# A change to a kernel

A Trainium2 kernel in raw Bass. Each change is traced through the code before it is run; then its result is given, and at the end why.

## The inputs

From the reference program:

~~~python
D_MODEL = 1024
BATCH = 1
SEQ = 512
DEPTH = 2
MEM_LEN = 256
GROUP_WIDTH = D_MODEL // 2
N_GROUPS = 4
MIX_WIDTH = N_GROUPS * GROUP_WIDTH
SWA_HEADS = 8
SWA_KV_HEADS = 2
SWA_HEAD_DIM = GROUP_WIDTH // SWA_HEADS
WINDOW = 128
REL_BUCKETS = 32
REL_MAX_DIST = 128
GDN_HEADS = 4
GDN_HEAD_DIM = GROUP_WIDTH // GDN_HEADS
GDN_CONV = 4
GDN_CHUNK = 64
MLA_HEADS = 4
MLA_NOPE_DIM = 128
MLA_ROPE_DIM = 64
MLA_V_DIM = GROUP_WIDTH // MLA_HEADS
MLA_Q_RANK = D_MODEL // 4
MLA_KV_RANK = D_MODEL // 8
ROPE_THETA = 10000.0
Q_BLOCK = 128
MEM_HEADS = 4
MEM_HEAD_DIM = GROUP_WIDTH // MEM_HEADS
RMS_EPS = 1e-6
NEG_INF = -1e30
IN_SPLITS = (
    SWA_HEADS * SWA_HEAD_DIM,
    SWA_KV_HEADS * SWA_HEAD_DIM,
    SWA_KV_HEADS * SWA_HEAD_DIM,
    GROUP_WIDTH,
    3 * GROUP_WIDTH,
    GDN_HEADS,
    GDN_HEADS,
    GROUP_WIDTH,
    MLA_Q_RANK,
    MLA_KV_RANK,
    MLA_ROPE_DIM,
    GROUP_WIDTH,
    MEM_HEADS * MEM_HEAD_DIM,
    GROUP_WIDTH,
)
D_IN = sum(IN_SPLITS)
~~~

The reference program's inputs, by name, type and shape:

~~~text
x: float32 [1, 512, 1024]
mem: float32 [1, 256, 1024]
positions: int32 [1, 512]
rel_bias: float32 [32, 8]
norm_pre: float32 [2, 1024]
norm_post: float32 [2, 1024]
w_in: float32 [2, 1024, 5320]
attn_sinks: float32 [2, 8]
gdn_conv_w: float32 [2, 4, 1536]
gdn_a_log: float32 [2, 4]
gdn_dt_bias: float32 [2, 4]
gdn_norm: float32 [2, 128]
mla_q_norm: float32 [2, 256]
mla_kv_norm: float32 [2, 128]
mla_w_uq: float32 [2, 256, 768]
mla_w_ukv: float32 [2, 128, 1024]
mem_norm: float32 [2, 1024]
mem_w_kv: float32 [2, 1024, 1024]
w_out: float32 [2, 2048, 1024]
~~~

## The kernel

This version passes the check below. Parts that the changes do not touch are left out, as marked.

~~~python
from contextlib import ExitStack
import itertools
import math
import numpy as np
import concourse.bass as bass
from concourse import mybir
F32 = mybir.dt.float32
F32R = mybir.dt.float32r
BF16 = mybir.dt.bfloat16
I32 = mybir.dt.int32
ALU = mybir.AluOpType
ACT = mybir.ActivationFunctionType
AX = mybir.AxisListType
P = 128
S, D, DEPTH, MEM = 512, 1024, 2, 256
T = S // P
KD = D // P
GW = D // 2
NH = 4
SWA_H, SWA_D = 8, 64
NOPE, ROPE = 128, 64
BUCKETS, MAX_DIST = 32, 128
CH = 64
# ... lines 24 to 27 left out
FB = 512
CONV = 4
OFF = {}
_at = 0
for _n, _w in (("a_q", 512), ("a_k", 128), ("a_v", 128), ("a_z", 512), ("b_q", 512), ("b_k", 512),
               ("b_v", 512), ("b_ab", 8), ("b_z", 512), ("c_q", 256), ("c_kv", 128), ("c_kr", 64),
               ("c_z", 512), ("d_q", 512), ("d_z", 512)):
    OFF[_n] = _at
    _at += _w
D_IN = _at
CONST_AT = {}
# ... lines 39 to 41 left out
    cols = []
# ... lines 43 to 59 left out
    half = BUCKETS // 2
# ... lines 61 to 65 left out
CONSTS = constants()
WC = KD * P
RAW_SLOTS, SPLIT_SLOTS = 4, 2
OUT_K = list(range(12, 16)) + list(range(4, 8)) + list(range(8, 12)) + list(range(0, 4))
MIX_SLOTS = 4
# ... lines 71 to 76 left out
GROUPS = [("D", h) for h in range(NH)] + [("C", h) for h in range(NH)] + [("A", blk) for blk in range(T)]
# ... lines 78 to 81 left out
LN_EXP = "natural_log_exp_and_others"
SCALE = {"D": float(P) ** -0.5, "C": float(NOPE + ROPE) ** -0.5, "A": 1.0}
def attention(units, fillers=()):
    steps, fillers = [], list(fillers)
    n = len(units)
    for i in range(n + 4):
# ... lines 88 to 95 left out
        if i >= 4:
            u = units[i - 4]
            if u == LAST_UNIT[GROUP_OF[u]]:
                steps.append(("pv", GROUP_OF[u]))
# ... lines 100 to 107 stand in the diff
STEPS += [("ab", 0), ("square", ("l2.", 0)), ("square", ("l2.", 1)), ("av", 0), ("ab_turn", 0), ("l2", 0),
          ("square", ("l2.", 2)), ("log_decay", 0), ("av_turn", 0), ("l2", 1), ("square", ("l2.", 3)),
          ("l2", 2), ("square", ("l2.", 4)), ("cum", 0), ("l2", 3)]
# ... lines 111 to 118 left out
for _n in range(S // CH):
    STEPS += [("state_v", _n)] + ([("gate", f"{'bc'[_n // 4]}_z.{_n % 4}")] if _n else []) + [("state_o", _n)]
STEPS += [("square", ("on", 0)), ("square", ("on", 1)), ("proj", "c_q.0"), ("delta_out", 0), ("square", ("on", 2)),
          ("proj", "c_q.1"), ("delta_out", 1), ("square", ("on", 3)), ("proj", "ckv"), ("delta_out", 2), ("square", ("c", 0)),
          ("proj", "ak"), ("delta_out", 3), ("square", ("c", 1)), ("rope", "k"), ("c_norm", 0), ("square", ("c", 2)),
          ("proj", "a_q.0"), ("c_norm", 1), ("proj", "a_q.1")]
# ... lines 125 to 135 stand in the diff
    for _c in {"proj": [_i], "gate": [_i], "mv": [f"mv.{_i}"], "av": ["av"], "ab": ["ab"], "out": [f"out.{_i}"],
               "rope": ["kr", "krs"] if _i == "k" else [],
# ... lines 138 to 143 stand in the diff
        "params": lambda: [("params", "A")],
        "xt": lambda: [(f"xt{i}.{kk}", "V") for kk in range(2)],
# ... lines 146 to 186 left out
    for kind, i in STEPS:
# ... lines 188 to 194 left out
        elif kind in ("l2", "qg", "delta_out", "c_norm"):
# ... lines 196 to 198 left out
TH_AT = {name: i for i, (name, _) in enumerate(TH)}
def sq_uses():
    uses = []
    for kind, i in STEPS:
# ... lines 203 to 207 left out
SQ_AT = {name: i for i, (name, _) in enumerate(SQ)}
N_PARAM_ROWS = KD + KD + 2 + 1 + 1 + 12 * CONV
PRE, MEMN, CQN, CKVN, GDNN, CONVW = 0, KD, 2 * KD, 2 * KD + 2, 2 * KD + 3, 2 * KD + 4
class Memory:
    def __init__(self, nc, ctx):
        def sb(name, shape, dt=F32):
            return ctx.enter_context(nc.sbuf_tensor(name, shape, dt))
        self.consts = sb("consts", [P, CONSTS.shape[1]])
        self.x = sb("x_rows", [P, T, D])
        self.h_hi = sb("h_hi", [P, KD, S], F32R)
        self.h_lo = sb("h_lo", [P, KD, S], F32R)
        self.w_raw = sb("w_raw", [P, RAW_SLOTS, WC])
        self.w_hi = sb("w_hi", [P, SPLIT_SLOTS, WC], F32R)
        self.w_lo = sb("w_lo", [P, SPLIT_SLOTS, WC], F32R)
        self.mix = sb("mix", [P, 16, S])
# ... lines 223 to 226 left out
        self.sq = sb("sq", [P, 2, S])
        self.prow = sb("param_rows", [N_PARAM_ROWS, P])
        self.pcol = sb("param_cols", [P, N_PARAM_ROWS])
# ... lines 230 to 235 stand in the diff
        n = int(np.prod(shape))
        v = self.arena[:, at:at + n]
        if len(shape) == 2:
            v = v.rearrange("p (a b) -> p a b", b=shape[1])
        elif len(shape) == 3:
            v = v.rearrange("p (a b c) -> p a b c", b=shape[1], c=shape[2])
        return v
    def const(self, name):
        at, n = CONST_AT[name]
# ... lines 245 to 255 stand in the diff
    SLAB = 64
    PER = 16
# ... lines 258 to 261 left out
    memT = m.mix[:, 8:12, :].rearrange("p k s -> p (k s)").rearrange("p (k c) -> p k c", k=KD)
    posi = hs[:, 0:512].bitcast(I32)
    posf = hs[:, 512:1024]
    wini = hs[:, 1024:1280].bitcast(I32)
    winf = hs[:, 1280:1536]
    ang, kk, red = hs[:, 1536:2048], hs[:, 2048:2560], hs[:, 2560:3072]
# ... lines 268 to 276 stand in the diff
        @block.sync
        def _(sp):
            sp.dma_start(m.consts[:, :], consts[:, :]).then_inc(s_const, 16)
            sp.dma_start(memr, mem[0].rearrange("(t p) d -> p t d", p=P)).then_inc(s_mem, 16)
# ... lines 281 to 302 stand in the diff
            n = 0
            for half in range(2):
                for g in range(1 - half, 4):
                    pool.wait_ge(s_free, first + last[(half, g)] + 1)
# ... lines 307 to 318 left out
        def _(act):
            act.wait_ge(s_mem, 16)
            for t in range(2):
                act.activation(junk, memr[:, t, :], ACT.Square, accum_out=ss[:, t:t + 1]).then_inc(s_stat, 1)
                act.wait_ge(s_stat, t + 1)
            act.wait_ge(s_const, 16)
            act.activation(lg, ss, ACT.Ln, scale=1.0 / D, bias=m.const("eps")).then_inc(s_stat, 1)
            act.wait_ge(s_stat, 3)
            act.activation(rs, lg, ACT.Exp, scale=-0.5).then_inc(s_mact, 1)
            act.wait_ge(s_trig, 1)
# ... lines 329 to 334 stand in the diff
            def link(ins):
                chain[0] += 1
                ins.then_inc(s_chain, 1)
                dve.wait_ge(s_chain, chain[0])
            dve.wait_ge(s_pos, 80)
# ... lines 340 to 350 left out
            def make_steps(sl):
# ... lines 352 to 354 left out
                lo = 32 if sl < 2 else 0
                for a in ((32, 64), (64, 128)) if lo else ((0, 128),):
                    ins = dve.scalar_tensor_tensor(
# ... lines 358 to 382 left out
            for t in range(2):
                dve.tensor_scalar(memr[:, t, :], memr[:, t, :], rs[:, t:t + 1], None, ALU.mult).then_inc(s_xs, 1)
            made = 1
            for i, task in enumerate(tasks):
                bank = m.ps[:, i % BANKS, :]
                if task[0] == "mem":
                    _, mt, kh = task
                    dve.wait_ge(s_fill, i + 1)
# ... lines 391 to 396 stand in the diff
                    made += 1
                dve.wait_ge(s_fill, i + 1)
                k0 = (sl % 2) * SLAB + part * PER
                dve.tensor_reduce(stage[:, 2 * g + sl // 2 - 1, :, k0:k0 + PER].rearrange("p h k -> p k h"),
                                  bank[:, 0:PER * 24].rearrange("p (k s h) -> p k h s", s=3, h=8),
                                  AX.X, ALU.add).then_inc(s_free, 1)
        @block.tensor
        def _(pe):
            pe.wait_ge(s_const, 16)
            for i, task in enumerate(tasks):
                bank = m.ps[:, i % BANKS, :]
                if i >= BANKS:
                    pe.wait_ge(s_free, i - BANKS + 1)
                if task[0] == "mem":
                    _, mt, kh = task
                    pe.wait_ge(s_xs, mt + 1)
                    for k in range(4):
                        last = pe.transpose(bank[:, k * P:(k + 1) * P], memr[:, mt, (4 * kh + k) * P:(4 * kh + k + 1) * P],
# ... lines 415 to 420 stand in the diff
                pe.wait_ge(s_steps, sl + 1)
                for k in range(PER):
                    last = pe.matmul(bank[:, 24 * k:24 * (k + 1)], steps[sl % 2][32 * g:32 * g + 32, part * PER + k, :],
# ... lines 424 to 438 stand in the diff
    dqT = m.view(9216, NH, S)
    ptD = m.view(11264, 2, 2, S)
# ... lines 441 to 460 left out
    uqr = m.mix[:, 3, :].rearrange("p (k b c) -> p k b c", k=2, b=2)
    ukv = m.arena[:, 13824:14848].rearrange("p (h c) -> p h c", h=NH)
# ... lines 463 to 474 stand in the diff
    gdiff, eg, ed, nbeg, vbs = (sm[:, 224 + 16 * i:240 + 16 * i] for i in range(5))
    gle = sm[:, 304:336].rearrange("p (t h c) -> p t h c", t=T, h=NH)
    ss2, lg2, rs2 = sm[:, 336:344], sm[:, 344:348], sm[:, 348:352]
    def th4(ap):
        return ap.rearrange("p (t h) -> p t h", t=T)
    def weights(name):
        return w[name][bass.ds(l, 1)]
    def done(name):
        who, n = freed(TASK_AT[name])
        return (s_act if who == "A" else s_dve), n
    def filled(name):
        return s_fill, TASK_AT[name] + 1
    def th_free(i):
        name, by = TH[i - 2]
        return done(name) if by == "bank" else used(name)
    def used(name):
        return s_thused, sum(by == "th" for _, by in TH[:TH_AT[name] + 1])
    def bank(name):
        return m.ps[:, TASK_AT[name] % BANKS, :]
# ... lines 494 to 498 left out
    def mix_ready(n):
# ... lines 500 to 502 left out
        return done({0: f"pv{len(GROUPS) - 1}", 2: f"pv{k - 4}", 3: f"pv{k - 12}"}[k // 4])
    def prob_of(u):
# ... lines 505 to 581 stand in the diff
                if kind == "solve_a":
                    lv, t = i
                    pool.wait_ge(*done(f"br{t}"))
                    if lv:
                        pool.wait_ge(*filled(f"p{(lv - 1, t)}"))
# ... lines 587 to 591 left out
        def _(pe):
            ident, ones = m.const("ident"), m.const("ones")
            def open_bank(name):
                i = TASK_AT[name]
                if i >= BANKS:
                    who, n = freed(i - BANKS)
                    pe.wait_ge(s_act if who == "A" else s_dve, n)
# ... lines 599 to 605 stand in the diff
                    pe.wait_ge(*before_lo)
                yield hi, other_lo
            def project(out, chunk, rhs_hi, rhs_lo, before_lo=None):
                n = 0
                for wt, rhs in passes(chunk, rhs_hi, rhs_lo, before_lo):
                    for k in range(KD):
                        last = pe.matmul(out, wt[:, k, :], rhs[:, k, :], start=(n == 0), stop=(n == 3 * KD - 1))
                        n += 1
                return last
# ... lines 615 to 621 stand in the diff
                    for kk in range(2):
                        b = open_bank(f"xt{i}.{kk}")
                        for k in range(4):
                            last = pe.transpose(b[:, k * P:(k + 1) * P], xs[:, i, (4 * kk + k) * P:(4 * kk + k + 1) * P], ident)
                        last.then_inc(s_fill, 1)
                elif kind in ("proj", "gate", "conv"):
# ... lines 628 to 635 stand in the diff
                elif kind == "mv":
                    if i == 0:
                        for mt in range(2):
# ... lines 639 to 645 stand in the diff
                            b = bank(f"mv{mt}")
                            pe.matmul(b, mem_hi[:, 2 * i + k, ms], hi[:, k, :], start=(i == 0 and k == 0), stop=False)
# ... lines 648 to 878 left out
                elif kind == "out":
                    if i == 0:
                        for t in range(T):
                            for n in range(2):
# ... lines 883 to 889 stand in the diff
                        for n in range(2):
                            b, c = bank(f"y{t}.{n}"), slice(n * FB, (n + 1) * FB)
# ... lines 892 to 899 left out
        def _(act):
            chain = [0]
            def link(ins):
                chain[0] += 1
                ins.then_inc(s_actc, 1)
                act.wait_ge(s_actc, chain[0])
            eps = m.const("eps")
            def tanh_half(src, name, first_wait):
                at = TH_AT[name]
# ... lines 909 to 927 left out
            def inv_root(task, name, scale):
                at = TH_AT[name]
# ... lines 930 to 934 left out
            def load_uq():
                act.dma_start(uq, weights("mla_w_uq").rearrange("a (k p) c -> p (a k) c", p=P)).then_inc(s_uq, 16)
                for k in range(2):
                    src = weights("mla_w_uq")[:, k * P:(k + 1) * P, :].rearrange("a p (h c) -> p (a h) c", h=NH)
                    swapped, plain = (x[:, k, :, :].rearrange("p b c -> p (b c)").rearrange("p (h c) -> p h c", h=NH) for x in (uqs, uqr))
                    for half in range(2):
                        c0 = NOPE + 32 * (1 - half)
                        act.dma_start(swapped[:, :, 32 * half:32 * half + 32], src[:, :, c0:c0 + 32]).then_inc(s_uq, 16)
                    act.dma_start(plain, src[:, :, NOPE:NOPE + ROPE]).then_inc(s_uq, 16)
                act.dma_start(ukv.rearrange("p h c -> p (h c)"), weights("mla_w_ukv").rearrange("a p c -> p (a c)")).then_inc(s_uq, 16)
            def load_bias(blk):
                lo = P if blk == 0 else 0
                act.dma_start(bias[:, blk % 2, :, lo:2 * P], bias_dram[blk, :, :, lo:2 * P]).then_inc(s_bias[blk % 2], 16)
            def copy(task, dst, src, scale=1.0):
                act.wait_ge(*filled(task))
# ... lines 950 to 972 stand in the diff
                    b = bank(f"proj {i}")
                    if group == "mk":
                        copy(f"proj {i}", mkT[:, j, :], b[:, 0:MEM])
                    else:
                        dst = {"d_q": dqT[:, j, :], "c_q": craw[:, min(j, 1), :], "ckv": craw[:, 2, :], "ak": akT,
# ... lines 978 to 1076 left out
                elif kind == "qg":
                    at = TH_AT[f"qg{i}"]
# ... lines 1079 to 1092 left out
                elif kind in ("qn", "kn", "cv"):
                    if (kind, i) == ("kn", 0):
                        act.wait_ge(s_mixB, NH)
                    dst = {"qn": qnT, "kn": knT, "cv": cvr}[kind][:, i, :]
# ... lines 1097 to 1122 stand in the diff
        def _(dve):
            chain = [0]
            def link(ins):
                chain[0] += 1
                ins.then_inc(s_dvec, 1)
                dve.wait_ge(s_dvec, chain[0])
            def th(name):
                at = TH_AT[name]
# ... lines 1131 to 1144 left out
            def l2_scale(j):
                t = th(f"l2{j}")
                dve.scalar_tensor_tensor(out=qkvT[:, j, :], in0=qkvT[:, j, :], scalar=0.5 * (float(P) ** -0.5 if j < 4 else 1.0),
                                         in1=t, op0=ALU.mult, op1=ALU.mult).then_inc(s_thused, 1)
            def delta_gate(h):
                t = th(f"delta_out{h}")
                dve.scalar_tensor_tensor(out=oT[:, h, :], in0=oT[:, h, :], scalar=col(GDNN), in1=t,
                                         op0=ALU.mult, op1=ALU.mult).then_inc(s_thused, 1)
                dve.wait_ge(*used(f"delta_out{h}"))
                dve.wait_ge(*done(f"gate b_z.{h}"))
# ... lines 1155 to 1171 stand in the diff
                                          over_free(m.pcol[:, PRE + 4 * kk:PRE + 4 * kk + 4]), ALU.mult).then_inc(s_dve, 1)
                elif kind == "h_split":
                    dve.wait_ge(*filled("mv1"))
                    for t in range(T):
                        tc = slice(t * P, (t + 1) * P)
                        dve.wait_ge(s_hhi, t + 1)
                        dve.tensor_tensor(m.h_lo[:, :, tc], hf[:, :, tc], m.h_hi[:, :, tc], ALU.subtract).then_inc(s_hlo, 1)
# ... lines 1179 to 1335 left out
                elif kind == "rope":
                    dst = krT if i == "k" else qrT[:, i, :]
# ... lines 1338 to 1340 left out
                    dve.tensor_tensor(prob_ca[:, 0, :], bank(f"ropes{i}"), m.sinT[:, :], ALU.mult).then_inc(s_dve, 1)
                    dve.wait_ge(*done(f"ropes{i}"))
                    dve.tensor_tensor(dst, dst, prob_ca[:, 0, :], ALU.add).then_inc(s_rope, 1)
                    dve.wait_ge(s_rope, ["k", 0, 1].index(i) + 1)
                elif kind == "mix_split":
                    dve.wait_ge(s_xhi, i + 1)
# ... lines 1347 to 1354 stand in the diff
                        for n in range(2):
                            c = slice(n * FB, (n + 1) * FB)
                            dve.scalar_tensor_tensor(out=ytmp[:, n, :], in0=bank(f"y{t}.{n}"), scalar=rs2[:, t:t + 1], in1=gpost[:, c],
                                                     op0=ALU.mult, op1=ALU.mult).then_inc(s_dve, 1)
                        for n in range(2):
# ... lines 1360 to 1374 stand in the diff
              "y_sum_ready", "y_rstd_ready"]
def program(nc, ins, out):
    with ExitStack() as ctx:
        m = Memory(nc, ctx)
        bias_dram = nc.dram_tensor("swa_bias", (T, P, SWA_H, 2 * P), F32, kind="Internal").ap()
        sems = [m._sem(n) for n in LAYER_SEMS]
        w = {n: ins[n] for n in ("norm_pre", "norm_post", "w_in", "attn_sinks", "gdn_conv_w", "gdn_a_log", "gdn_dt_bias",
# ... lines 1382 to 1388 stand in the diff
                @block.gpsimd
                def _(pool):
# ... lines 1391 to 1400 left out
def kernel(**inputs):
# ... lines 1402 to 1406 left out
    arrays, args = {}, {}
# ... lines 1408 to 1410 left out
        args[name] = nc.dram_tensor(f"in_{name}", a.shape, _mybir.dt.from_np(a.dtype), kind="ExternalInput").ap()
    arrays["in_consts"] = CONSTS
    args["consts"] = nc.dram_tensor("in_consts", CONSTS.shape, _mybir.dt.float32, kind="ExternalInput").ap()
# ... lines 1414 to 1417 left out
~~~

## The check

Each version is built for the chip and then run in the instruction-level simulator with its race detector on. The run must end, and the outputs must be finite and agree with the reference within bounds. A version can fail by a data race, a semaphore race, a deadlock, NaN or inf, wrong values, a read of memory that it has not written, or a refusal by the build. The simulator fills memory that was never written with NaN and refuses most reads of bytes that still belong to an earlier tile.

## Change 1, to the kernel above

~~~diff
--- before.py
+++ after.py
@@ -100,8 +100,7 @@
     return steps + fillers
 def mixed(*runs):
     return [x for row in itertools.zip_longest(*runs) for x in row if x is not None]
-STEPS = [("params", 0)]
-STEPS += mixed([("proj", f"mk.{h}") for h in range(NH)], [("xt", t) for t in range(T)])
+STEPS = mixed([("proj", f"mk.{h}") for h in range(NH)], [("xt", t) for t in range(T)])
 STEPS += [("mv", c) for c in range(NH)] + [("h_split", 0)]
 STEPS += [("proj", f"d_q.{h}") for h in range(NH)] + [("gate", f"d_z.{j}") for j in range(4)]
 STEPS += attention(range(0, 8), [("conv", j) for j in range(12)])
@@ -125,11 +124,12 @@
 STEPS += [("qn", h) for h in range(NH)] + [("kn", h) for h in range(NH)] + [("cv", t) for t in range(T)]
 STEPS += [("rope", 0), ("rope", 1)]
 STEPS += [("proj", f"a_q.{j}") for j in range(2, 4)] + [("gate", f"a_z.{j}") for j in range(4)]
+STEPS += [("params", 0)]
 STEPS += attention(range(8, 40))
 STEPS += [("mix_split", n) for n in range(MIX_SLOTS)]
 for _n in range(16):
-    STEPS += [("out", _n)] + ([("mix_split", _n + MIX_SLOTS)] if _n + MIX_SLOTS < 16 else [])
-STEPS += [("residual", 0)]
+    STEPS += [("out", _n)] + ([("mix_split", _n + MIX_SLOTS)] if _n + MIX_SLOTS < 16 else []) + ([("memory", 0)] if _n == 12 else [])
+STEPS += [("residual", t) for t in range(T + 2)]
 CHUNKS, CHUNK_USER = [], {}
 for _s in STEPS:
     _kind, _i = _s
@@ -138,6 +138,8 @@
                "conv": [f"b_{'qkv'[_i // 4 % 3]}.{_i % 4}"] if _kind == "conv" else []}.get(_kind, []):
         CHUNKS.append(_c)
         CHUNK_USER[_c] = _s
+CHUNK_USER["out.15"] = ("residual", 2)
+assert len(CHUNKS) % RAW_SLOTS == 0
 def tasks_of(step):
     kind, i = step
     return {
@@ -230,6 +232,10 @@
         self.stat = sb("stat", [P, 5, 2 * len(UNITS)])
         self.small = sb("small", [P, 352])
         self.arena = sb("arena", [P, 17920])
+        self.alog, self.dtb, self.sink = self.small[:, 12:16], self.small[:, 16:20], self.small[:, 20:28]
+        self.ss, self.lg, self.rstd = (self.small[:, 4 * i:4 * i + 4] for i in range(3))
+        self.mem_hi, self.mem_lo = (self.h_lo[:, 4 * i:4 * i + 4, :].rearrange("p k s -> p (k s)").rearrange(
+            "p (k c) -> p k c", k=KD) for i in range(2))
         self.ps = ctx.enter_context(nc.psum_tensor("ps", [P, BANKS, FB], F32))
         self._sem = lambda name: ctx.enter_context(nc.semaphore(name))
     def view(self, at, *shape):
@@ -245,11 +251,55 @@
         return self.consts[:, at:at + n]
 def heads(ap):
     return ap.rearrange("p (h c) -> p h c", h=NH)
-def prologue(nc, m, ctx, args, bias_dram, mem_dram):
+def pieces(w, l, name, slot):
+    def weights(src):
+        return w[src][bass.ds(l, 1)]
+    group, j = (name.split(".") + ["0"])[:2]
+    j = int(j)
+    n = 8 if name == "ab" else P
+    grid = slot[:, 0:KD * n].rearrange("p (k c) -> p k c", k=KD)
+    def cols(c0, n, at, src="w_in"):
+        return grid[:, :, at:at + n], weights(src)[:, :, c0:c0 + n].rearrange("a (k p) c -> p (a k) c", p=P)
+    if group == "mk":
+        return [cols(j * P, P, 0, "mem_w_kv")]
+    if group == "mv":
+        return [(slot.rearrange("p (k c) -> p k c", k=2),
+                 weights("mem_w_kv")[:, 2 * j * P:2 * (j + 1) * P, GW:2 * GW].rearrange("a (k p) c -> p (a k) c", p=P))]
+    if group == "ckv":
+        return [cols(OFF["c_kv"], P, 0)]
+    if group == "kr":
+        return [cols(OFF["c_kr"], ROPE, ROPE * i) for i in range(2)]
+    if group == "krs":
+        return [cols(OFF["c_kr"] + 32 * (1 - i % 2), 32, 32 * i) for i in range(4)]
+    if group in ("ak", "av", "ab"):
+        return [cols(OFF[{"ak": "a_k", "av": "a_v", "ab": "b_ab"}[group]], n, 0)]
+    if group in ("a_q", "a_z"):
+        return [cols(OFF[group] + 256 * half + 64 * j, 64, 64 * half) for half in range(2)]
+    if group == "out":
+        k = OUT_K[j]
+        if k < 4:
+            return [(slot[64 * half:64 * half + 64, :],
+                     weights("w_out")[:, 256 * half + 64 * k:256 * half + 64 * k + 64, :].rearrange("a p c -> (a p) c"))
+                    for half in range(2)]
+        return [(slot, weights("w_out")[:, k * P:(k + 1) * P, :].rearrange("a p c -> (a p) c"))]
+    return [cols(OFF[group] + j * P, P, 0)]
+def load_rows(eng, m, w, l, sem):
+    for name, at, n in (("norm_pre", PRE, KD), ("mem_norm", MEMN, KD), ("mla_q_norm", CQN, 2), ("mla_kv_norm", CKVN, 1),
+                        ("gdn_norm", GDNN, 1)):
+        eng.dma_start(m.prow[at:at + n, :], w[name][bass.ds(l, 1)].rearrange("a (k p) -> (a k) p", p=P)).then_inc(sem, 16)
+    eng.dma_start(m.prow[CONVW:CONVW + 12 * CONV, :],
+                  w["gdn_conv_w"][bass.ds(l, 1)].rearrange("a t (j p) -> (a t j) p", p=P)).then_inc(sem, 16)
+def load_scalars(eng, m, w, l, sem):
+    for dst, name in ((m.alog, "gdn_a_log"), (m.dtb, "gdn_dt_bias"), (m.sink, "attn_sinks")):
+        eng.dma_start(dst, w[name][bass.ds(l, 1)].partition_broadcast(P).rearrange("p a c -> p (a c)")).then_inc(sem, 16)
+def prologue(nc, m, w, ctx, args, bias_dram, mem_dram):
     x, mem, positions, rel_bias, consts = args
     sem = m._sem
     s_const, s_x, s_mem, s_pos, s_rb, s_bias_out = (sem(n) for n in (
         "const_in", "x_in", "mem_in", "pos_in", "rb_in", "bias_out"))
+    s_rows, s_scal, s_chunk, s_hi, s_rest, s_memhi = (sem(n) for n in (
+        "pro_rows_in", "pro_scalars_in", "pro_chunks_in", "pro_w_rounded", "pro_w_split", "pro_mem_rounded"))
+    s_pcol, s_gained, s_memout = sem("pro_cols_ready"), sem("pro_mem_gained"), sem("mem_out")
     s_chain, s_stat, s_mact, s_xs, s_steps, s_fill, s_free, s_trig, s_tab, s_sel, s_delta, s_zero, s_posf = (sem(n) for n in (
         "pro_chain", "mem_sums", "mem_rstd", "mem_scaled", "steps_ready", "pro_filled", "pro_freed",
         "angles_ready", "trig_ready", "masked", "delta_ready", "rb_zero", "posf_ready"))
@@ -268,9 +318,11 @@
     ang2 = hs[:, 3072:3584]
     rb, rbp, dl, r1, r2 = (hs[:, 3584 + 8 * i:3592 + 8 * i] for i in range(5))
     parts = hs[:, 3640:3652].bitcast(BF16)
-    junk = m.w_raw[:, 0, :]
-    ss, lg, rs = m.small[:, 0:2], m.small[:, 2:4], m.small[:, 4:6]
+    mem_gained = m.mix[:, 12:16, :].rearrange("p k s -> p (k s)").rearrange("p (k c) -> p k c", k=KD)
+    junk = m.sq[:, :, :].rearrange("p a s -> p (a s)")
+    ss, lg, rs = m.small[:, 32:34], m.small[:, 34:36], m.small[:, 36:38]
     tasks = [("mem", mt, kh) for mt in range(2) for kh in range(2)]
+    tasks += [("params",)]
     first = len(tasks)
     tasks += [("bias", sl, g, part) for sl in range(4) for g in range(1 if sl < 2 else 0, 4) for part in range(SLAB // PER)]
     with nc.Block() as block:
@@ -281,22 +333,30 @@
             sp.dma_start(posi, positions[0:1, :].partition_broadcast(P).rearrange("p a s -> p (a s)")).then_inc(s_pos, 16)
             for g in range(4):
                 lo = max(g - 1, 0) * P
-                w = P if g == 0 else 2 * P
-                sp.dma_start(wini[32 * g:32 * g + 32, 2 * P - w:2 * P],
-                             positions[0:1, lo:lo + w].partition_broadcast(32).rearrange("p a s -> p (a s)")).then_inc(s_pos, 16)
+                n = P if g == 0 else 2 * P
+                sp.dma_start(wini[32 * g:32 * g + 32, 2 * P - n:2 * P],
+                             positions[0:1, lo:lo + n].partition_broadcast(32).rearrange("p a s -> p (a s)")).then_inc(s_pos, 16)
             sp.wait_ge(s_zero, 2)
             for g in range(4):
                 sp.dma_start(rb[32 * g:32 * g + 32, :], rel_bias[:, :]).then_inc(s_rb, 16)
                 sp.dma_start(rbp[32 * g + 1:32 * g + 32, :], rel_bias[0:BUCKETS - 1, :]).then_inc(s_rb, 16)
+            load_rows(sp, m, w, 0, s_rows)
+            for i in range(RAW_SLOTS):
+                for dst, src in pieces(w, 0, CHUNKS[i], m.w_raw[:, i, :]):
+                    sp.dma_start(dst, src).then_inc(s_chunk, 16)
+            load_scalars(sp, m, w, 0, s_scal)
             sp.dma_start(m.x[:, :, :], x[0].rearrange("(t p) d -> p t d", p=P)).then_inc(s_x, 16)
-            sp.wait_ge(s_x, 16)
-            sp.wait_ge(s_free, first)
-            sp.dma_start(mem_dram[:, :, :], memT).then_inc(s_x, 16)
-            sp.wait_ge(s_x, 32)
+            sp.wait_ge(s_free, first - 1)
+            sp.dma_start(mem_dram[:, :, :], memT).then_inc(s_memout, 16)
+            sp.wait_ge(s_memout, 16)
+            sp.wait_ge(s_scal, 3 * 16)
         @block.gpsimd
         def _(pool):
             pool.memset(rbp, 0.0).then_inc(s_zero, 1)
             pool.memset(m.pad[:, :, 0:CONV - 1], 0.0).then_inc(s_zero, 1)
+            for i in range(SPLIT_SLOTS):
+                pool.wait_ge(s_hi, i + 1)
+                pool.tensor_tensor(m.w_lo[:, i, :], m.w_raw[:, i, :], m.w_hi[:, i, :], ALU.subtract).then_inc(s_rest, 1)
             last = {}
             for i, (_, sl, g, part) in enumerate(tasks[first:]):
                 last[(sl // 2, g)] = i
@@ -329,6 +389,20 @@
             act.activation(m.cosT[:, :], ang2, ACT.Sin).then_inc(s_tab, 1)
             act.wait_ge(s_trig, 2)
             act.activation(m.sinT[:, :], ang, ACT.Sin).then_inc(s_tab, 1)
+            act.wait_ge(s_chunk, RAW_SLOTS * 16)
+            for i in range(SPLIT_SLOTS):
+                act.activation(m.w_hi[:, i, :], m.w_raw[:, i, :], ACT.Copy).then_inc(s_hi, 1)
+            act.wait_ge(s_x, 16)
+            for t in range(T):
+                act.activation(junk, m.x[:, t, :], ACT.Square, accum_out=m.ss[:, t:t + 1]).then_inc(s_stat, 1)
+                act.wait_ge(s_stat, 4 + t)
+            act.activation(m.lg, m.ss, ACT.Ln, scale=1.0 / D, bias=m.const("eps")).then_inc(s_stat, 1)
+            act.wait_ge(s_stat, 4 + T)
+            act.activation(m.rstd, m.lg, ACT.Exp, scale=-0.5).then_inc(s_stat, 1)
+            act.wait_ge(s_fill, first)
+            act.activation(m.pcol[:, :], m.ps[:, first - 1, 0:N_PARAM_ROWS], ACT.Copy).then_inc(s_pcol, 1)
+            act.wait_ge(s_gained, 1)
+            act.activation(m.mem_hi, mem_gained, ACT.Copy).then_inc(s_memhi, 1)
         @block.vector
         def _(dve):
             chain = [0]
@@ -391,6 +465,14 @@
                     dve.tensor_copy(memT[:, 4 * kh:4 * kh + 4, mt * P:(mt + 1) * P],
                                     bank.rearrange("p (k c) -> p k c", k=4)).then_inc(s_free, 1)
                     continue
+                if task[0] == "params":
+                    dve.wait_ge(s_pcol, 1)
+                    gain = m.pcol[:, MEMN:MEMN + KD].unsqueeze(2).to_broadcast([P, KD, MEM])
+                    dve.wait_ge(s_free, i)
+                    dve.tensor_tensor(mem_gained, memT, gain, ALU.mult).then_inc(s_gained, 1)
+                    dve.wait_ge(s_memhi, 1)
+                    dve.tensor_tensor(m.mem_lo, mem_gained, m.mem_hi, ALU.subtract).then_inc(s_free, 1)
+                    continue
                 _, sl, g, part = task
                 if made == sl + 1 and made < 4:
                     make_steps(made)
@@ -415,6 +497,11 @@
                                             m.const("ident"))
                     last.then_inc(s_fill, 1)
                     continue
+                if task[0] == "params":
+                    pe.wait_ge(s_rows, 6 * 16)
+                    pe.transpose(bank[:, 0:N_PARAM_ROWS], m.prow[:, :],
+                                 m.const("ident")[0:N_PARAM_ROWS, 0:N_PARAM_ROWS]).then_inc(s_fill, 1)
+                    continue
                 _, sl, g, part = task
                 if i == first:
                     pe.wait_ge(s_delta, 1)
@@ -424,15 +511,15 @@
                                      parts[32 * g:32 * g + 32, 0:24], start=True, stop=True)
                 last.then_inc(s_fill, 1)
 def layer(nc, m, l, w, bias_dram, mem_dram, layer_sems):
-    (s_fill, s_act, s_dve, s_slot, s_hi, s_split, s_part, s_par, s_mem, s_uq, s_bias, s_gpost, s_rstd, s_xs,
-     s_mhi, s_mlo, s_mfull, s_hhi, s_hlo, s_xhi, s_xlo, s_actc, s_dvec, s_neg, s_expA,
+    following = (l + 1) % DEPTH
+    (s_fill, s_act, s_dve, s_slot, s_hi, s_split, s_part, s_par, s_mem, s_uq, s_bias, s_gpost, s_scalars, s_xs,
+     s_mhi, s_mfull, s_hhi, s_hlo, s_xhi, s_xlo, s_actc, s_dvec, s_neg, s_expA,
      s_norm, s_taps, s_th, s_thused, s_sq, s_ab, s_nabs, s_ln1p, s_g, s_dec, s_diff, s_exps,
      s_bt, s_sol0, s_mixB, s_cq0, s_rope, s_xfin, s_ysum, s_yadd, s_y) = layer_sems
     xs = m.view(0, T, D)
     junk = m.arena[:, 4096:5120]
     memT = m.view(5120, KD, MEM)
-    mem_hi, mem_lo = (m.h_lo[:, 4 * i:4 * i + 4, :].rearrange("p k s -> p (k s)").rearrange("p (k c) -> p k c", k=KD)
-                      for i in range(2))
+    mem_hi, mem_lo = m.mem_hi, m.mem_lo
     hf = m.view(13824, KD, S)
     mkT = m.view(7168, NH, MEM)
     mvr = m.view(8192, 2, GW)
@@ -463,12 +550,11 @@
     aqT, akT = m.view(14848, NH, S), m.arena[:, 16896:17408]
     uq = m.mix[:, 0:3, :].rearrange("p k s -> p (k s)").rearrange("p (k c) -> p k c", k=2)
     bias = m.h_lo[:, :, :].rearrange("p k s -> p (k s)").bitcast(F32).rearrange("p (b h c) -> p b h c", b=2, h=8)
-    gpost = m.arena[:, 5120:6144]
-    ytmp = m.view(0, 2, S)
+    gpost = m.arena[:, 7168:8192]
+    ytmp = m.view(8192, 2, S)
     prob_d, prob_ca = m.view(13312, 2, S), m.pad[:, :, CONV - 1:CONV - 1 + S]
     sm = m.small
-    ss, lg, rstd = sm[:, 0:4], sm[:, 4:8], sm[:, 8:12]
-    alog, dtb, sink = sm[:, 12:16], sm[:, 16:20], sm[:, 20:28]
+    ss, lg, rstd, alog, dtb, sink = m.ss, m.lg, m.rstd, m.alog, m.dtb, m.sink
     abr = sm[:, 32:64].rearrange("p (t c) -> p t c", t=T)
     tb, beta, xdt, mx, nabs, lnp, g16, ea = (sm[:, 64 + 16 * i:80 + 16 * i] for i in range(8))
     gc = sm[:, 192:224]
@@ -505,77 +591,50 @@
         return (prob_d if UNITS[u][0] == "D" else prob_ca)[:, u % 2, :]
     def user_done(chunk):
         step = CHUNK_USER[chunk]
+        if chunk == "out.15":
+            return filled("y3.1")
         if step in PARTIAL:
             return s_part, PARTIAL.index(step) + 1
         name = {"kr": "ropek", "krs": "ropesk"}.get(chunk) or tasks_of(step)[-1][0]
         return filled(name)
-    def pieces(name, slot):
-        group, j = (name.split(".") + ["0"])[:2]
-        j = int(j)
-        n = 8 if name == "ab" else P
-        grid = slot[:, 0:KD * n].rearrange("p (k c) -> p k c", k=KD)
-        def cols(c0, n, at, src="w_in"):
-            return grid[:, :, at:at + n], weights(src)[:, :, c0:c0 + n].rearrange("a (k p) c -> p (a k) c", p=P)
-        if group == "mk":
-            return [cols(j * P, P, 0, "mem_w_kv")]
-        if group == "mv":
-            return [(slot.rearrange("p (k c) -> p k c", k=2),
-                     weights("mem_w_kv")[:, 2 * j * P:2 * (j + 1) * P, GW:2 * GW].rearrange("a (k p) c -> p (a k) c", p=P))]
-        if group == "ckv":
-            return [cols(OFF["c_kv"], P, 0)]
-        if group == "kr":
-            return [cols(OFF["c_kr"], ROPE, ROPE * i) for i in range(2)]
-        if group == "krs":
-            return [cols(OFF["c_kr"] + 32 * (1 - i % 2), 32, 32 * i) for i in range(4)]
-        if group in ("ak", "av", "ab"):
-            return [cols(OFF[{"ak": "a_k", "av": "a_v", "ab": "b_ab"}[group]], n, 0)]
-        if group in ("a_q", "a_z"):
-            return [cols(OFF[group] + 256 * half + 64 * j, 64, 64 * half) for half in range(2)]
-        if group == "out":
-            k = OUT_K[j]
-            if k < 4:
-                return [(slot[64 * half:64 * half + 64, :],
-                         weights("w_out")[:, 256 * half + 64 * k:256 * half + 64 * k + 64, :].rearrange("a p c -> (a p) c"))
-                        for half in range(2)]
-            return [(slot, weights("w_out")[:, k * P:(k + 1) * P, :].rearrange("a p c -> (a p) c"))]
-        return [cols(OFF[group] + j * P, P, 0)]
-    n_pieces = [len(pieces(c, m.w_raw[:, 0, :])) for c in CHUNKS]
-    def arrived(i):
-        return s_slot[i % RAW_SLOTS], 16 * sum(n_pieces[i % RAW_SLOTS:i + 1:RAW_SLOTS])
+    n_chunks = len(CHUNKS)
+    n_pieces = [len(pieces(w, 0, c, m.w_raw[:, 0, :])) for c in CHUNKS + CHUNKS[:RAW_SLOTS]]
+    def wait_arrived(eng, i):
+        if i >= RAW_SLOTS:
+            eng.wait_ge(s_slot[i % RAW_SLOTS], 16 * sum(n_pieces[i % RAW_SLOTS + RAW_SLOTS:i + 1:RAW_SLOTS]))
+    def wait_split(eng, i):
+        if i >= SPLIT_SLOTS:
+            eng.wait_ge(s_split, i - SPLIT_SLOTS + 1)
     def slots(i):
-        n = KD * 8 if CHUNKS[i] == "ab" else WC
+        n = KD * 8 if CHUNKS[i % n_chunks] == "ab" else WC
         return m.w_raw[:, i % RAW_SLOTS, 0:n], m.w_hi[:, i % SPLIT_SLOTS, 0:n], m.w_lo[:, i % SPLIT_SLOTS, 0:n]
     def chunks_behind(step):
-        return [i + SPLIT_SLOTS for i, c in enumerate(CHUNKS) if CHUNK_USER[c] == step and i + SPLIT_SLOTS < len(CHUNKS)]
+        return [i + SPLIT_SLOTS for i, c in enumerate(CHUNKS) if CHUNK_USER[c] == step]
     def w_parts(chunk):
         i, n = CHUNKS.index(chunk), 8 if chunk == "ab" else P
         return [x[:, i % SPLIT_SLOTS, 0:KD * n].rearrange("p (k c) -> p k c", k=KD) for x in (m.w_hi, m.w_lo)]
     with nc.Block() as block:
         @block.sync
         def _(sp):
-            r = m.prow
-            sp.dma_start(memT, mem_dram[:, :, :]).then_inc(s_mem, 16)
-            rows = [("norm_pre", PRE, KD), ("mem_norm", MEMN, KD), ("mla_q_norm", CQN, 2), ("mla_kv_norm", CKVN, 1),
-                    ("gdn_norm", GDNN, 1)]
-            for name, at, n in rows:
-                sp.dma_start(r[at:at + n, :], weights(name).rearrange("a (k p) -> (a k) p", p=P)).then_inc(s_par, 16)
-            sp.dma_start(r[CONVW:CONVW + 12 * CONV, :],
-                         weights("gdn_conv_w").rearrange("a t (j p) -> (a t j) p", p=P)).then_inc(s_par, 16)
-            for dst, name in ((alog, "gdn_a_log"), (dtb, "gdn_dt_bias"), (sink, "attn_sinks")):
-                sp.dma_start(dst, weights(name).partition_broadcast(P).rearrange("p a c -> p (a c)")).then_inc(s_par, 16)
-            for i, chunk in enumerate(CHUNKS):
-                if i >= RAW_SLOTS:
-                    sp.wait_ge(s_split, i - RAW_SLOTS + 1)
-                for dst, src in pieces(chunk, m.w_raw[:, i % RAW_SLOTS, :]):
+            for i in range(RAW_SLOTS, n_chunks + RAW_SLOTS):
+                wait_split(sp, i - RAW_SLOTS)
+                for dst, src in pieces(w, l if i < n_chunks else following, CHUNKS[i % n_chunks], m.w_raw[:, i % RAW_SLOTS, :]):
                     sp.dma_start(dst, src).then_inc(s_slot[i % RAW_SLOTS], 16)
+                if i == 2 * RAW_SLOTS:
+                    load_rows(sp, m, w, following, s_par)
+                if i == CHUNKS.index("out.7"):
+                    sp.wait_ge(*done(f"pv{len(GROUPS) - 1}"))
+                    sp.dma_start(memT, mem_dram[:, :, :]).then_inc(s_mem, 16)
+                    load_scalars(sp, m, w, following, s_scalars)
+            sp.wait_ge(s_scalars, 3 * 16)
+            for i in range(n_chunks, n_chunks + RAW_SLOTS):
+                wait_arrived(sp, i)
         @block.gpsimd
         def _(pool):
             def rest(i):
                 raw, hi, lo = slots(i)
-                pool.wait_ge(s_hi, i + 1)
+                pool.wait_ge(s_hi, i - SPLIT_SLOTS + 1)
                 pool.tensor_tensor(lo, raw, hi, ALU.subtract).then_inc(s_split, 1)
-            for i in range(SPLIT_SLOTS):
-                rest(i)
             for kind, i in STEPS:
                 for c in chunks_behind((kind, i)):
                     rest(c)
@@ -599,7 +658,7 @@
                 return bank(name)
             def passes(chunk, other_hi, other_lo, before_lo=None):
                 hi, lo = w_parts(chunk)
-                pe.wait_ge(s_split, CHUNKS.index(chunk) + 1)
+                wait_split(pe, CHUNKS.index(chunk))
                 yield hi, other_hi
                 yield lo, other_hi
                 if before_lo:
@@ -615,7 +674,7 @@
             for kind, i in STEPS:
                 if kind == "params":
                     b = open_bank("params")
-                    pe.wait_ge(s_par, 9 * 16)
+                    pe.wait_ge(s_par, 6 * 16)
                     pe.transpose(b[:, 0:N_PARAM_ROWS], m.prow[:, :], ident[0:N_PARAM_ROWS, 0:N_PARAM_ROWS]).then_inc(s_fill, 1)
                 elif kind == "xt":
                     pe.wait_ge(s_xs, i + 1)
@@ -628,8 +687,7 @@
                     chunk = f"b_{'qkv'[i // 4]}.{i % 4}" if kind == "conv" else i
                     b = open_bank(f"conv{i}" if kind == "conv" else f"{kind} {i}")
                     if chunk.startswith("mk"):
-                        pe.wait_ge(s_mhi, 1)
-                        project(b[:, 0:MEM], chunk, mem_hi, mem_lo, (s_mlo, 1)).then_inc(s_fill, 1)
+                        project(b[:, 0:MEM], chunk, mem_hi, mem_lo).then_inc(s_fill, 1)
                     else:
                         pe.wait_ge(s_hhi, T)
                         project(b, chunk, m.h_hi, m.h_lo, (s_hlo, T)).then_inc(s_fill, 1)
@@ -639,7 +697,7 @@
                             open_bank(f"mv{mt}")
                     at = CHUNKS.index(f"mv.{i}")
                     hi, lo = (x.rearrange("p (k c) -> p k c", k=2) for x in slots(at)[1:])
-                    pe.wait_ge(s_split, at + 1)
+                    wait_split(pe, at)
                     for mt in range(2):
                         ms = slice(mt * P, (mt + 1) * P)
                         for k in range(2):
@@ -883,7 +941,7 @@
                                 open_bank(f"y{t}.{n}")
                     x_hi, x_lo = (m.h_hi[:, 2 * (i % MIX_SLOTS) + j, :] for j in range(2))
                     w_hi, w_lo = m.w_hi[:, CHUNKS.index(f"out.{i}") % SPLIT_SLOTS, :], m.w_lo[:, CHUNKS.index(f"out.{i}") % SPLIT_SLOTS, :]
-                    pe.wait_ge(s_split, CHUNKS.index(f"out.{i}") + 1)
+                    wait_split(pe, CHUNKS.index(f"out.{i}"))
                     pe.wait_ge(s_xlo, i + 1)
                     for t in range(T):
                         rows = slice(t * P, (t + 1) * P)
@@ -950,23 +1008,16 @@
                 act.activation(dst, src, ACT.Copy, scale=scale).then_inc(s_act, 1)
             def round_chunk(i):
                 raw, hi, _ = slots(i)
-                act.wait_ge(*arrived(i))
-                if i >= SPLIT_SLOTS:
-                    act.wait_ge(*user_done(CHUNKS[i - SPLIT_SLOTS]))
+                wait_arrived(act, i)
+                act.wait_ge(*user_done(CHUNKS[i - SPLIT_SLOTS]))
                 act.activation(hi, raw, ACT.Copy).then_inc(s_hi, 1)
             for kind, i in STEPS:
                 if kind == "params":
-                    act.preload_act_table_set(LN_EXP)
+                    act.wait_ge(*used("c_norm1"))
                     copy("params", m.pcol[:, :], bank("params")[:, 0:N_PARAM_ROWS])
-                    for t in range(T):
-                        link(act.activation(junk, m.x[:, t, :], ACT.Square, accum_out=ss[:, t:t + 1]))
-                        if t == 1:
-                            act.wait_ge(s_mfull, 1)
-                            act.activation(mem_hi, memT, ACT.Copy).then_inc(s_mhi, 1)
-                    link(act.activation(lg, ss, ACT.Ln, scale=1.0 / D, bias=eps))
-                    act.activation(rstd, lg, ACT.Exp, scale=-0.5).then_inc(s_rstd, 1)
-                    for c in range(SPLIT_SLOTS):
-                        round_chunk(c)
+                elif kind == "memory":
+                    act.wait_ge(s_mfull, 1)
+                    act.activation(mem_hi, memT, ACT.Copy).then_inc(s_mhi, 1)
                 elif kind == "proj":
                     group, j = (i.split(".") + ["0"])[:2]
                     j = int(j)
@@ -1097,26 +1148,33 @@
                     copy(f"{kind}{i}", dst, bank(f"{kind}{i}"))
                 elif kind == "mix_split":
                     if i == 0:
+                        act.wait_ge(*filled(f"pv{len(GROUPS) - 1}"))
                         act.dma_start(gpost, weights("norm_post").partition_broadcast(P).rearrange("p a c -> p (a c)")).then_inc(s_gpost, 16)
                     act.wait_ge(*mix_ready(i))
                     if i >= MIX_SLOTS:
                         act.wait_ge(s_part, PARTIAL.index(("out", i - MIX_SLOTS)) + 1)
                     act.activation(m.h_hi[:, 2 * (i % MIX_SLOTS), :], m.mix[:, OUT_K[i], :], ACT.Copy).then_inc(s_xhi, 1)
                 elif kind == "residual":
-                    act.preload_act_table_set(LN_EXP)
-                    def root(t):
+                    if i == 0:
+                        act.preload_act_table_set(LN_EXP)
+                    if i < T:
+                        for n in range(2):
+                            act.wait_ge(*filled(f"y{i}.{n}"))
+                            act.activation(junk[:, 0:FB], bank(f"y{i}.{n}"), ACT.Square,
+                                           accum_out=ss2[:, 2 * i + n:2 * i + n + 1]).then_inc(s_ysum, 1)
+                            act.wait_ge(s_ysum, 2 * i + n + 1)
+                    t = i - 1
+                    if 0 <= t < T:
                         act.wait_ge(s_yadd, t + 1)
                         link(act.activation(rs2[:, t:t + 1], lg2[:, t:t + 1], ACT.Ln, scale=1.0 / D, bias=eps))
                         act.activation(rs2[:, t:t + 1], rs2[:, t:t + 1], ACT.Exp, scale=-0.5).then_inc(s_y, 1)
-                    for t in range(T):
-                        for n in range(2):
-                            act.wait_ge(*filled(f"y{t}.{n}"))
-                            act.activation(junk[:, 0:FB], bank(f"y{t}.{n}"), ACT.Square,
-                                           accum_out=ss2[:, 2 * t + n:2 * t + n + 1]).then_inc(s_ysum, 1)
-                            act.wait_ge(s_ysum, 2 * t + n + 1)
-                        if t:
-                            root(t - 1)
-                    root(T - 1)
+                    t = i - 2
+                    if 0 <= t < T:
+                        act.wait_ge(s_xfin, 2 * t + 2)
+                        link(act.activation(junk, m.x[:, t, :], ACT.Square, accum_out=ss[:, t:t + 1]))
+                    if i == T + 1:
+                        link(act.activation(lg, ss, ACT.Ln, scale=1.0 / D, bias=eps))
+                        link(act.activation(rstd, lg, ACT.Exp, scale=-0.5))
                 for c in chunks_behind((kind, i)):
                     round_chunk(c)
         @block.vector
@@ -1155,17 +1213,17 @@
                 dve.scalar_tensor_tensor(out=m.mix[:, 4 + h, :], in0=oT[:, h, :], scalar=0.5, in1=m.mix[:, 4 + h, :],
                                          op0=ALU.mult, op1=ALU.mult).then_inc(s_mixB, 1)
             for kind, i in STEPS:
-                if kind == "params":
+                if kind == "memory":
                     dve.wait_ge(*done("params"))
                     dve.wait_ge(s_mem, 16)
                     dve.tensor_tensor(memT, memT, over_free(m.pcol[:, MEMN:MEMN + KD], MEM), ALU.mult).then_inc(s_mfull, 1)
                     dve.wait_ge(s_mfull, 1)
                     dve.wait_ge(s_mhi, 1)
-                    dve.tensor_tensor(mem_lo, memT, mem_hi, ALU.subtract).then_inc(s_mlo, 1)
-                    dve.wait_ge(s_rstd, 1)
-                    for t in range(T):
-                        dve.tensor_scalar(xs[:, t, :], m.x[:, t, :], rstd[:, t:t + 1], None, ALU.mult).then_inc(s_xs, 1)
+                    link(dve.tensor_tensor(mem_lo, memT, mem_hi, ALU.subtract))
                 elif kind == "xt":
+                    if i == 0:
+                        for t in range(T):
+                            dve.tensor_scalar(xs[:, t, :], m.x[:, t, :], rstd[:, t:t + 1], None, ALU.mult).then_inc(s_xs, 1)
                     for kk in range(2):
                         dve.wait_ge(*filled(f"xt{i}.{kk}"))
                         dve.tensor_tensor(hf[:, 4 * kk:4 * kk + 4, i * P:(i + 1) * P], heads(bank(f"xt{i}.{kk}")),
@@ -1347,8 +1405,13 @@
                     slot = 2 * (i % MIX_SLOTS)
                     dve.tensor_tensor(m.h_hi[:, slot + 1, :], m.mix[:, OUT_K[i], :], m.h_hi[:, slot, :], ALU.subtract).then_inc(s_xlo, 1)
                 elif kind == "residual":
-                    dve.wait_ge(s_gpost, 16)
-                    def add(t):
+                    if i == 0:
+                        dve.wait_ge(s_gpost, 16)
+                    if i < T:
+                        dve.wait_ge(s_ysum, 2 * i + 2)
+                        dve.tensor_tensor(lg2[:, i:i + 1], ss2[:, 2 * i:2 * i + 1], ss2[:, 2 * i + 1:2 * i + 2], ALU.add).then_inc(s_yadd, 1)
+                    t = i - 1
+                    if 0 <= t < T:
                         dve.wait_ge(s_y, t + 1)
                         if t:
                             dve.wait_ge(s_xfin, 2 * t)
@@ -1360,15 +1423,9 @@
                             c = slice(n * FB, (n + 1) * FB)
                             dve.wait_ge(*done(f"y{t}.{n}"))
                             dve.tensor_tensor(m.x[:, t, c], m.x[:, t, c], ytmp[:, n, :], ALU.add).then_inc(s_xfin, 1)
-                    for t in range(T):
-                        dve.wait_ge(s_ysum, 2 * t + 2)
-                        dve.tensor_tensor(lg2[:, t:t + 1], ss2[:, 2 * t:2 * t + 1], ss2[:, 2 * t + 1:2 * t + 2], ALU.add).then_inc(s_yadd, 1)
-                        if t:
-                            add(t - 1)
-                    add(T - 1)
 LAYER_SEMS = ["bank_filled", "freed_by_act", "freed_by_dve", "chunk_in0", "chunk_in1", "chunk_in2", "chunk_in3", "w_rounded", "w_split",
-              "part_done", "params_in", "memory_in", "uq_in", "bias_in0", "bias_in1", "gpost_in", "rstd_ready", "xs_ready",
-              "mem_hi_ready", "mem_lo_ready", "mem_gained", "h_hi_ready", "h_lo_ready", "mix_hi_ready", "mix_lo_ready",
+              "part_done", "params_in", "memory_in", "uq_in", "bias_in0", "bias_in1", "gpost_in", "scalars_in", "xs_ready",
+              "mem_hi_ready", "mem_gained", "h_hi_ready", "h_lo_ready", "mix_hi_ready", "mix_lo_ready",
               "act_chain", "dve_chain", "neg_max_ready", "exp_ready", "prob_ready", "taps_done", "th_ready", "th_used",
               "squares_ready", "ab_ready", "nabs_ready", "ln1p_ready", "log_decay_ready", "decay_ready", "diff_ready", "exps_ready",
               "level_ready", "solve0_ready", "mix_delta_ready", "cq0_ready", "rope_ready", "x_ready", "y_sums_ready",
@@ -1382,7 +1439,7 @@
                                  "gdn_norm", "mla_q_norm", "mla_kv_norm", "mla_w_uq", "mla_w_ukv", "mem_norm", "mem_w_kv", "w_out")}
         grouped = sems[0:3] + [sems[3:7]] + sems[7:13] + [sems[13:15]] + sems[15:]
         mem_dram = nc.dram_tensor("mem_normed", (P, KD, MEM), F32, kind="Internal").ap()
-        prologue(nc, m, ctx, (ins["x"], ins["mem"], ins["positions"], ins["rel_bias"], ins["consts"]), bias_dram, mem_dram)
+        prologue(nc, m, w, ctx, (ins["x"], ins["mem"], ins["positions"], ins["rel_bias"], ins["consts"]), bias_dram, mem_dram)
         with nc.Fori(0, DEPTH) as l:
             layer(nc, m, l, w, bias_dram, mem_dram, grouped)
             with nc.Block() as block:
~~~

### Trace

1. The hunks, in order.
   - STEPS: `params` moves behind the `a_z` gates, `memory` follows `out` 12, and `residual` becomes T+2 = 6 steps.
   - CHUNKS: `out.15` gets user `("residual", 2)`, plus an assert that the count divides by 4.
   - Memory: named slices of `small` and `h_lo`.
   - `pieces`, `load_rows` and `load_scalars` become module functions.
   - Prologue: loads rows, four chunks and scalars; splits two chunks; computes x's rstd, `pcol` and the memory split. It adds task `params`, moves `junk` to `sq`, and adds nine semaphores.
   - Layer: `following`, `gpost` at 7168, `ytmp` at 8192, chunk indices 4..n+3, loads for the next trip, removed waits, a new semaphore tuple.

2. Prologue loads. `CHUNKS[0..3]` are mk.0 to mk.3, since `mixed` puts the four mk projections, interleaved with xt, at the head and xt has no chunk. Each has one piece, so `s_chunk` ends at 64 and `act.wait_ge(s_chunk, RAW_SLOTS * 16)` is the full count. `load_rows` issues 5+1 DMAs, 96, and PE waits `6 * 16`. Scalars are 3 DMAs, and sp waits 48. Only full sums are waited on, which is safe under the DMA rule in the Trainium skill (DMA: Bandwidth & Descriptors) on transfers in flight together on one semaphore.

3. Does `s_stat` still line up? The memory squares give 1 and 2, Ln gives 3. The x squares give 4, 5, 6, 7 and wait `4 + t`. Ln makes 8, the wait is `4 + T` = 8, then Exp. `junk` is 2·512 = 1024 columns, equal to D, and each square is waited on before the next overwrites it. The memory's `ss, lg, rs` at columns 32 to 37 miss `m.ss` (0..3) and the scalars (12..27).

4. Prologue task `params`. The memory tasks are i = 0..3, `params` is 4, `first` = 5. PE fills bank 4; act waits `s_fill >= 5` and reads `m.ps[:, 4]`. DVE waits `s_pcol`, then `s_free >= 4`, writes `mem_gained`; act rounds after `s_gained`; DVE subtracts after `s_memhi` and brings `s_free` to 5. With BANKS at 8 (y0.0 to y3.1 need eight open banks), bank 4 is refilled by task 12, which waits for 5. sp's `s_free, first - 1` = 4 means the memT copies are finished; later accesses to memT only read.

5. Can the prologue stall? DVE waits on act, and act has waited on `s_trig`, `s_chunk`, `s_x` and `s_fill`. sp issues chunks and x before its own `s_free` wait. PE's fifth task needs rows only. `s_trig` is raised in an omitted DVE line; the printed task branches do not raise it, so it precedes the task loop. Pool waits `s_hi` first, and its later work waits on `s_free`, so nothing loops back.

6. Do `mem_hi`/`mem_lo` in `h_lo` or `mem_gained` in mix 12..15 hit prologue scratch? Where `hs`, `steps`, `stage` and `memr` lie is in omitted lines. Nothing printed places them there: memT takes mix 8..11, and the new tile is 12..15. No fault can be built on this.

7. Weight ring, first trip. sp's i = 4, 5 call `wait_split` with 0, 1: no wait, and raw slots 0 and 1 were split in the prologue. i = 6 waits for chunk 2, `s_split >= 1`. Act rounds chunk 2 after mk.0's task is filled and after `wait_arrived(2)`, which waits nothing because the prologue loaded it. Pool's `s_hi, i - 2 + 1` = 1 matches. Chunk 4 waits `s_slot[0] >= 16 * n_pieces[4]`, from slice `[4:5:4]`.

8. Ring, last trip, n chunks. After `out` 13 comes n-1, after `out` 14 comes n, and after `residual` 2 comes n+1, still ascending. For n+1, `user_done("out.15")` is `filled("y3.1")`, the last fill. Whether `("out", 14)` is in PARTIAL is an omitted line. sp's last reload, n+3, waits for n-1. n divides by 4, so raw and split slots line up with the prologue's state. sp finally waits for the four arrivals; n and n+1 end split.

9. Removed `s_mhi`/`s_mlo`/`s_rstd` waits on PE and DVE: the values now come from the previous Block. In-layer, `mem_hi` is waited on by DVE, `mem_lo` by `link`, `rstd` by `link`. The last `s_split` and the prologue's `s_rest` go unwaited, so the Block's end must order them; the old code similarly carried the last `m.x` adds across to the next trip's squares. The Trainium skill does not say how a Block ends.

10. Is `pcol` overwritten too soon? Its printed layer uses are PRE in xt, GDNN in delta_out and, with omitted bodies, conv and c_norm. Act's copy waits `used("c_norm1")`; DVE's delta_out steps are earlier in the list. MEMN is read after `done("params")`. `prow` is refilled at i = 8; its last reader is in an earlier Block and the next waits `s_par` 96. All 8+8+2+1+1+48 = 68 rows are written.

11. The next trip's memory. At `out.7` sp waits `done` of the last pv, then loads memT (5120..7167) and scalars, so sink and the attention's arena readers are finished. After `out` 12, DVE waits `s_mem`, scales and raises `s_mfull`; act writes `mem_hi` over the bias area, whose attention is over; DVE waits `s_mhi`. `out` uses `h_hi` only. sp's transfer depends on neither this step nor later chunks, so no cycle appears.

12. Residual. gpost (7168..8191) loads after the last pv is filled; ytmp (8192..9215), memT and junk (4096..5119) are disjoint. At step 0 act squares y0; DVE adds the sums. Step 1 takes rs2 of tile 0 and DVE writes x tile 0, `s_xfin` = 2. Step 2 act waits `2 * 0 + 2` and squares x0. Step 5 waits 8 for tile 3, then Ln and Exp, linked. ytmp reuse keeps its `s_xfin, 2 * t` wait. Act and DVE walk the same six steps, and where one waits on the other it is for earlier work.

13. Names. The semaphore list drops `rstd_ready` and `mem_lo_ready`, adds `scalars_in` in the same tuple position; slices 3:7 and 13:15 still hold chunk and bias. Is `following` legal for `bass.ds`? It is an expression on the loop value: 1 on the first trip, 0 on the last; builder support for `%` is not shown.

14. No failing line is found. The riskiest new access is the carried chunk n+1 overwriting the slot of `out.15`, closed by `filled("y3.1")` and the final `wait_arrived`. The leftover doubt is omitted scratch placement and PARTIAL. The forecast is a pass.

Verdict before the run: it passes the check (chance of passing: 77 in 100).

### Result

The version passed the check.

## Why change 1 passed

A near version failed with a semaphore race:

~~~text
SemaphoreRace: SP (I-83) increments semaphore 150:x_in from 16 to 32 and is not ordered after Activation (I-156)'s wait for it >= 16, which can be met by SP (I-81) (incremented it to 16) and also by this update: on hardware the wait may pass after either.
~~~

From that version to this one:

~~~diff
--- before.py
+++ after.py
@@ -300,5 +300,5 @@
     s_rows, s_scal, s_chunk, s_hi, s_rest, s_memhi = (sem(n) for n in (
         "pro_rows_in", "pro_scalars_in", "pro_chunks_in", "pro_w_rounded", "pro_w_split", "pro_mem_rounded"))
-    s_pcol, s_gained = sem("pro_cols_ready"), sem("pro_mem_gained")
+    s_pcol, s_gained, s_memout = sem("pro_cols_ready"), sem("pro_mem_gained"), sem("mem_out")
     s_chain, s_stat, s_mact, s_xs, s_steps, s_fill, s_free, s_trig, s_tab, s_sel, s_delta, s_zero, s_posf = (sem(n) for n in (
         "pro_chain", "mem_sums", "mem_rstd", "mem_scaled", "steps_ready", "pro_filled", "pro_freed",
@@ -348,6 +348,6 @@
             sp.dma_start(m.x[:, :, :], x[0].rearrange("(t p) d -> p t d", p=P)).then_inc(s_x, 16)
             sp.wait_ge(s_free, first - 1)
-            sp.dma_start(mem_dram[:, :, :], memT).then_inc(s_x, 16)
-            sp.wait_ge(s_x, 32)
+            sp.dma_start(mem_dram[:, :, :], memT).then_inc(s_memout, 16)
+            sp.wait_ge(s_memout, 16)
             sp.wait_ge(s_scal, 3 * 16)
         @block.gpsimd
~~~

The easiest place to break was the prologue's store of the memory to `mem_dram`. Activation now runs `act.wait_ge(s_x, 16)` before squaring `m.x`, while SP, once it has issued the load of `x`, waits only on `s_free, first - 1`, which is 4, before it issues that store. Those four counts come from the memory copies on the Vector engine, whose inputs Activation finished before its `s_x` wait. They therefore do not show that the wait has passed, or that the load of `x` which it counts has completed.

In the near version the store also incremented `s_x`. That is the message's update from 16 to 32, unordered after Activation's wait for 16. Here the store uses `.then_inc(s_memout, 16)` and SP waits on `s_memout`, so `s_x` has one increment and one meaning. The kernel before the change shared `s_x` too, but its printed wait for 16 was SP's own `sp.wait_ge(s_x, 16)`, placed before the store.

The deciding rule is the message's. The Trainium skill (DMA: Bandwidth & Descriptors) supports it: with two DMAs in flight on one semaphore, early engine completions of the second can fill the count for the first. On a chip the near version could then square parts of `x` not yet landed (not run).

The trace in hindsight. The forecast was right. The nearest deciding step is 2, which applies the full-sum rule to the rows (96), chunks (64) and scalars (48) but never tests `s_x` against the store. Step 5 mentions `s_free` and x without asking whether the store may increment `s_x`, and step 1 only counts the nine new semaphores. The near version's risk was thus avoided without being examined. Step 14 names the carried chunk as riskiest; its closing lines hold. Steps 5 (`s_trig`), 6 (scratch placement), 8 (PARTIAL), 9 (Block end) and 10 (c_norm bodies) rested partly on left-out lines or unstated behaviour. The pass settles those for the checker, and `following` as accepted by the build.

To carry over. When a change adds a wait on another engine to a DMA semaphore, list every later increment of that semaphore and find the line that orders each after the wait or after the increments that the wait counted; otherwise give the later DMA its own semaphore.
